# A change to a kernel

A Trainium2 kernel in raw Bass. Each change is traced through the code before it is run; then its result is given, and at the end why.

## The inputs

From the reference program:

~~~python
D_MODEL = 1024
BATCH = 1
SEQ = 512
DEPTH = 2
DA_HEADS = 4
DA_QK_DIM = 64
DA_V_DIM = 2 * DA_QK_DIM
DA_QK_WIDTH = DA_HEADS * 2 * DA_QK_DIM
DA_WIDTH = DA_HEADS * DA_V_DIM
ROPE_THETA = 500000.0
ROT_DIM = DA_QK_DIM // 4
Q_BLOCK = 128
HG_HEADS = 4
HG_K_DIM = 128
HG_V_DIM = 128
HG_K_WIDTH = HG_HEADS * HG_K_DIM
HG_V_WIDTH = HG_HEADS * HG_V_DIM
HG_CHUNK = 64
FFN_HIDDEN = -(-8 * D_MODEL // (3 * 256)) * 256
NORM_EPS = 1e-6
IN_SIZES = (DA_QK_WIDTH, DA_QK_WIDTH, DA_WIDTH,
            HG_K_WIDTH, HG_K_WIDTH, HG_K_WIDTH, HG_V_WIDTH, HG_V_WIDTH,
            D_MODEL, D_MODEL)
IN_WIDTH = sum(IN_SIZES)
D_MIX = D_MODEL
HEAD_DIM = 64
D_SC = D_MIX // 4
D_ATT = D_MIX // 2
D_CC = D_MIX // 4
N_Q_HEADS = D_ATT // HEAD_DIM
N_KV_HEADS = 2
GQA_GROUP = N_Q_HEADS // N_KV_HEADS
SC_WIDTH = 3
CC_WIDTH = 31
WINDOW = 128
BLOCK = 128
ROPE_THETA_2 = 10000.0
D_FF = 2816
LN_EPS = 1e-5
ALPHA = (2.0 * DEPTH) ** 0.25
BETA = (8.0 * DEPTH) ** -0.25
def setup_inputs(seed=0):
    out = dict(first_inputs(seed))
    for name, value in second_inputs(seed + 1).items():
        if name != "x":
            out[name + "_2"] = value
    return out
def setup_inputs(seed=0):
    import zlib
    import numpy as np
    out = dict(_drawn_inputs(seed))
    spreads = {}
    factors = {'da_norm': 4.342,
     'hg_norm': 6.102,
     'ffn_norm': 2.739,
     'attn_sink_2': 8.0,
     'cc_conv_b_2': 8.0,
     'cc_ln_g_2': 8.0,
     'cc_ln_b_2': 8.0}
    for name, (base, spread) in spreads.items():
        noise = np.random.default_rng([zlib.crc32(name.encode()), seed]).standard_normal(out[name].shape)
        drawn = base * np.exp(spread * noise) if base else spread * noise
        out[name] = __import__('jax').numpy.asarray(drawn.astype(out[name].dtype))
    for name, factor in factors.items():
        out[name] = (out[name] * factor).astype(out[name].dtype)
    return out
~~~

## The kernel

This version passes the check below. Parts that the changes do not touch are left out, as marked.

~~~python
import itertools
import math
from contextlib import ExitStack
import numpy as np
import concourse.bass as bass
from concourse import mybir
F32 = mybir.dt.float32
F32R = mybir.dt.float32r
U8 = mybir.dt.uint8
I32 = mybir.dt.int32
ALU = mybir.AluOpType
ACT = mybir.ActivationFunctionType
AXX = mybir.AxisListType.X
P = 128
D_MODEL = 1024
SEQ = 512
DEPTH = 2
KT = D_MODEL // P
FF = 2816
FT = FF // P
CHUNK = 8
DOWN_ROWS = FT - CHUNK
DOWN_ORDER = (4, 5, 6, 7, 0, 1, 2, 3)
IN_ORDER = tuple(range(KT))
HEADS = 4
QB = SEQ // P
EPS = 1e-6
LN_EPS = 1e-5
ALPHA = (2.0 * DEPTH) ** 0.25
ROPE_THETA = 500000.0
ROPE_THETA_2 = 10000.0
DA_SCALE = 64 ** -0.5
Z_FLOOR = -40.0
GATE_FLOOR = -80.0
LEVELS = (64, 32, 16, 8, 4, 2, 1)
N_PROJ, N_AB, N_WO, N_GU, N_DOWN = 48, 8, 8, 2 * FT, FT
CH1 = N_PROJ + N_AB + N_WO + N_GU + N_DOWN
# ... lines 38 to 44 stand in the diff
SCRATCH_ROW = 10
HALF = SEQ // 2
N_IN2, N_OUT2 = 16, 8
CH2 = 2 * (N_GU + N_DOWN) + N_IN2 + N_OUT2
T_Q, T_K, T_V, T_BQ, T_FF, T_FB, T_BI, T_BG, N_T = range(0, 36, 4)
T_GATES = (T_V, T_FB, T_BI, T_FF)
T_HEAD = (T_FF, T_FB, T_Q, T_K, T_BI, T_V, T_BQ, T_BG)
N_HEAD = len(T_HEAD)
PARTNER = [m + 8 if m < 8 else m - 8 if m < 16 else m for m in range(32)]
N_FILL = 10
LAST_GATES = ((2, 0), (3, 0), (2, 1), (3, 1), (2, 2), (3, 2), (0, 3), (1, 3), (2, 3), (3, 3))
def fill_chunk(h, c):
    return N_HEAD + N_FILL * h + c
def is_gate(h, c):
    return h == HEADS - 1 or c >= N_HEAD
def fill_row(h, c):
    if h == HEADS - 1:
        gate, head = LAST_GATES[c]
        return T_GATES[gate] + head
    if c < N_HEAD:
        return T_HEAD[c] + h + 1
    return T_GATES[c - N_HEAD] + h
def fill_tiles():
    return [fill_row(h, c) + (N_T if is_gate(h, c) else 0) for h in range(HEADS) for c in range(N_FILL)]
T2_SB, T2_SC, T2_SH, T2_Q, T2_K, T2_V, T2_CA, T2_CG = 0, 2, 4, 6, 10, 11, 12, 14
HEAD_DIMS = [*range(0, 16), *range(32, 48), *range(16, 32), *range(48, 64)]
HEAD_PAIRS = [h for t in range(4) for h in (t, t + 4)]
PARTNER2 = [m + 16 if m < 16 else m - 16 for m in range(32)]
CC_TAPS = 31
IN_TILES = (12, 14, 13, 15, 6, 10, 11, 7, 8, 2, 4, 9, 3, 5, 0, 1)
N_FIRST = 7
SIGMOID_CHUNKS = (1, 3)
PAIRS = 16
MIXED = ((2, 4), (3, 5), (10, 11), (12, 13), (14, 15), (6, 7), (8, 9), (0, 1))
MIX_ORDER = (2, 3, 4, 0, 1, 6, 7, 5)
FILLS2 = ((5, 0, 0), (2, 1, 1)) + ((2, 1, 2), (2, 1, 1)) * 7
def chunks_done_before(p):
    now = [sum(sum(f) for f in FILLS2[:q]) // CHUNK for q in (max(p - 1, 0), p)]
    return range(N_FIRST + now[0], N_FIRST + now[1])
SC_TAPS = 3
def quads(f):
    return FT // 2 - PLAIN_TURNS[f]
def quad_chunks(f):
    return 4 * quads(f)
def quad_blocks(f):
    return PRODUCTS * quads(f)
def token_splits(f):
    return 6 if f < N_SCALED else 4
def scaled_tiles(f):
    return KT if f < N_SCALED else 0
def weight_sums(f):
    return 4 * quads(f)
def earlier(f, count):
    return sum(count(g) for g in PLAIN_TURNS if g < f)
C_AN, C_FN, C_DN, C_HN, C_LBF, C_LBB, C_LAM, C_LI, C_OLI = 0, 8, 16, 20, 24, 28, 32, 36, 37
C_FIN = 38
NP1 = C_FIN + KT
C2_G = (0, 16, 32)
C2_B = (8, 24, 40)
C2_SW = 48
C2_CW = C2_SW + 2 * SC_TAPS
C2_CB = C2_CW + 2 * CC_TAPS
C2_CG = C2_CB + 2
# ... lines 108 to 124 left out
def build(nc, a_parked, a_x, a_wts, a_par1, a_par2, a_pos, a_c1, a_m1, a_c2, a_out):
    ctx = ExitStack()
    with ctx:
# ... lines 128 to 144 left out
        hid_hi = place("hid_hi", [P, FT, SEQ], F32R, at=m_base)
        hid_lo = place("hid_lo", [P, FT, SEQ], F32R, at=m_base + FT * 2 * KB)
# ... lines 147 to 203 left out
        early_lo = place("early_lo", [P, KT, SEQ], F32R, at=m_base + (FT + SCRATCH_ROW) * 2 * KB)
        early = place("early", [P, KT, SEQ], at=m_base + (FT + SCRATCH_ROW) * 2 * KB)
        N1 = early[:, 0:4, HALF:]
        xn = [place(f"x_normalized{i}", [P, 4, SEQ], at=m_base + (FT * i + SCRATCH_ROW + KT) * 2 * KB) for i in range(2)]
        rstd_ff = place("rstd_ff", [P, SEQ], at=m_base + (FT + SCRATCH_ROW - 1) * 2 * KB)
# ... lines 209 to 279 left out
        s_whi = sem("w_hi_ready")
        s_wlo_pool = sem("w_lo_by_pool_ready")
        s_wlo = sem("w_lo_ready")
        s_used = sem("chunk_used")
# ... lines 284 to 408 left out
        e_used = sem("block_used")
# ... lines 410 to 435 left out
        def token_done(f, i):
            return earlier(f, token_splits) + earlier(f, quad_blocks) + i + 1
# ... lines 438 to 451 left out
        def used(f, b):
            return earlier(f, quad_blocks) + b + 1
# ... lines 454 to 461 left out
        def parked(f):
            before = sum(16 * (KT if g < DEPTH else 2 if g < N_SCALED else 1) for g in PLAIN_TURNS if g <= f)
# ... lines 464 to 466 left out
        PARKED_FOR_ATTENTION = 16 * KT + (back(0) if 0 in PLAIN_TURNS else 0)
# ... lines 468 to 486 left out
        def _(eng):
# ... lines 488 to 511 left out
            def load_quads(f, c0):
# ... lines 513 to 537 left out
                eng.wait_ge(e_lo, block_done(f, quad_blocks(f) - 1))
# ... lines 539 to 541 left out
            for f in PLAIN_TURNS:
                gu = quad_pairs(f)
                load_pairs(start, gu + 2 * PLAIN_TURNS[f])
                load_quads(f, (gu + 2 * PLAIN_TURNS[f]) * 2)
# ... lines 546 to 552 left out
        def _(eng):
# ... lines 554 to 556 left out
            def split_hi(pair, s):
                eng.wait_ge(s_raw[s], (pair + 1) * 16)
                eng.wait_ge(s_used, pair * 2 + s + 1)
                act(w_hi[:, s].rearrange("p a b -> p (a b)"), raw[:, s, :], ACT.Copy).then_inc(s_whi, 1)
            def split_pairs(pair0, n):
                with eng.Fori(0, n) as j:
                    for s in range(2):
                        split_hi(pair0 + j + 1, s)
            def split_chunk(c):
                split_hi(c // 2, c % 2)
            def h_hi_of(version, i, k, gain):
                eng.wait_ge(s_xr, 8 * version + i + 1)
                act(h_hi[:, k, :], x[:, k, :], ACT.Copy, scale=gain(k)).then_inc(s_hhi, 1)
            def square(source, value, i, k):
                eng.wait_ge(source, value)
                act(squared[i][:], x[:, k, :], ACT.Square).then_inc(s_sq, 1)
            def next_stage(version, c0, order, gain, park=False):
                for i, k in enumerate(order):
                    split_chunk(c0 + i + 2)
                    h_hi_of(version, i, k, gain)
                    square(s_xr, 8 * version + i + 1, i, k)
                    if park:
                        eng.dma_start(a_parked[:, k, :], x[:, k, :]).then_inc(s_park, 16)
            def rstd_of(n, bank, width, eps_col, out=rstd):
                eng.wait_ge(s_squ, n + 1)
                act(lnt[:], bank[:], ACT.Ln, bias=epsc[:, eps_col:eps_col + 1], scale=1.0 / width)
                eng.drain()
                act(out[:], lnt[:], ACT.Exp, scale=-0.5).then_inc(s_rstd, 1)
            def statistics(n, pair, out=rstd):
                split_hi(pair + 1, 0)
                rstd_of(n, ps[7], D_MODEL, 0, out)
                split_hi(pair + 1, 1)
            def gate_up(pair0, f, scaled, folded=None):
                def turn(j, splits=((1, 0), (1, 1)), later=((1, 0), (1, 1)), folded=None):
                    for t in range(2):
                        pair = pair0 + j * 2 + t
                        n = f * FT + j * 2 + t
                        for d, s in later if t else splits:
                            split_hi(pair + d, s)
                        if scaled:
                            eng.wait_ge(s_tg, n + 1)
                            act(stg[t][:], stg[t][:], ACT.Silu).then_inc(s_silu, 1)
                        elif folded is not None and t == 0:
                            eng.wait_ge(s_fg, folded + 1)
                            act(stg[0][:], stg[0][:], ACT.Silu, bias=folded_sums[:, 1:2]).then_inc(s_silu, 1)
                        else:
                            eng.wait_ge(s_used, pair * 2 + 3)
                            act(stg[t][:], ps[2 * t][:], ACT.Silu).then_inc(s_silu, 1)
                        eng.wait_ge(s_hidf, n + 1)
                        act(row(hid_hi, j * 2 + t), stg[t][:], ACT.Copy).then_inc(s_hidh, 1)
                eng.preload_act_table_set("silu_and_others")
                if f in PLAIN_TURNS:
                    if scaled:
                        turn(0, ())
                    else:
                        turn(0, ((2, 0),), ((1, 1),), folded)
                    quad_turns(f, pair0, scaled)
                else:
                    if scaled:
                        turn(0, ())
                    else:
                        turn(0, ((2, 0),), ((1, 1),), folded)
                    with eng.Fori(1, FT // 2) as j:
                        turn(j)
                eng.preload_act_table_set("natural_log_exp_and_others")
            def quad_turns(f, pair0, scaled):
                plain, n_quads = PLAIN_TURNS[f], quads(f)
                def plain_silu(p):
                    t = p % 2
                    if scaled:
                        eng.wait_ge(s_tg, f * FT + p + 1)
                        act(stg[t][:], stg[t][:], ACT.Silu).then_inc(s_silu, 1)
                    else:
                        eng.wait_ge(s_used, (pair0 + p) * 2 + 3)
                        act(stg[t][:], ps[2 * t][:], ACT.Silu).then_inc(s_silu, 1)
                def plain_hidden(p):
                    eng.wait_ge(s_hidf, f * FT + p + 1)
                    act(hid_hi[:, p, :], stg[p % 2][:], ACT.Copy).then_inc(s_hidh, 1)
                def token_hi(n, out, src):
                    eng.wait_ge(e_sum, token_sums_done(f, n))
                    act(out, src, ACT.Copy).then_inc(e_hi, 1)
                def sums_hi():
                    token_hi(3, T2_hi[:], T2[:])
                    token_hi(1, early_hi[:, 0:4, HALF:], N1)
                    token_hi(2, N3_hi[:], N3[:])
                    token_hi(4, N4_hi[:], N4[:])
                def normalized_hi():
                    eng.wait_ge(e_sum, scaled_done(f, KT))
                    act(early_hi[:, 0:4, 0:HALF], xn[0][:, :, 0:HALF], ACT.Copy).then_inc(e_hi, 1)
                    act(early_hi[:, 4:8, :], xn[1][:], ACT.Copy).then_inc(e_hi, 1)
                def block_hi(b, src):
                    act(flat(quad_w(b)[0]), src, ACT.Copy).then_inc(e_hi, 1)
                def a11_hi(q):
                    eng.wait_ge(s_raw[0], 16 * (pair0 + 2 * plain + q + 1))
                    block_hi(PRODUCTS * q, raw[:, 0, :])
                def s2_hi(q):
                    eng.wait_ge(e_sum, s2_done(f, q))
                    block_hi(PRODUCTS * q + 1, raw[:, 0, :])
                def s1_hi(q):
                    eng.wait_ge(e_sum, s1_done(f, q))
                    block_hi(PRODUCTS * q + 2, S1[:])
                def second_silu(q):
                    eng.wait_ge(e_ev, ev_done(f, q, TAKE_C12))
                    act(up_s1, up_s1, ACT.Silu).then_inc(e_act, 1)
                def hidden_hi(q):
                    row0 = 2 * (plain + q)
                    eng.wait_ge(e_ev, ev_done(f, q, TIMES1))
                    act(hid_hi[:, row0:row0 + 2, :], gates[:], ACT.Copy).then_inc(s_hidh, 2)
                for p in range(2, 2 * plain - 1):
                    split_hi(pair0 + p + 1, 0)
                    if scaled and p == 2:
                        if f == N_SCALED - 1:
                            eng.wait_ge(e_sum, scaled_done(f, KT))
                            for i in range(2):
                                eng.dma_start(a_parked[:, 4 * i:4 * i + 4, :], xn[i][:]).then_inc(s_park, 16)
                        normalized_hi()
                    elif p == (3 if scaled else 2):
                        sums_hi()
                    split_hi(pair0 + p + 1, 1)
                    plain_silu(p)
                    plain_hidden(p)
                p = 2 * plain - 1
                c0 = (pair0 + 2 * plain) * 2
                eng.wait_ge(s_used, c0 + 1)
                a11_hi(0)
                s2_hi(0)
                plain_silu(p)
                eng.wait_ge(s_used, c0 + 2)
                s1_hi(0)
                plain_hidden(p)
                eng.drain()
                eng.sem_inc(s_whi, quad_chunks(f))
                eng.sem_inc(s_silu, quad_chunks(f) // 2)
                for q in range(n_quads):
                    b = PRODUCTS * q
                    if q:
                        eng.wait_ge(e_used, used(f, b - 1))
                        s1_hi(q)
                        second_silu(q - 1)
                    eng.wait_ge(e_sum, s3_done(f, q))
                    eng.wait_ge(e_used, used(f, b))
                    if q == 0:
                        eng.sem_inc(s_used, quad_chunks(f))
                        eng.wait_ge(e_lo, block_done(f, 0))
                        tiles, columns = (slice(0, KT), slice(0, SEQ)) if scaled else (slice(0, 4), slice(HALF, SEQ))
                        for to, of in ((h_hi, early_hi), (h_lo, early_lo)):
                            eng.dma_start(to[:, tiles, columns].bitcast(F32), of[:, tiles, columns].bitcast(F32)).then_inc(e_copy, 16)
                    block_hi(b + 3, S3[:])
                    if q:
                        eng.wait_ge(e_ev, ev_done(f, q - 1, TIMES0))
                    act(up_s0, halves(ps[0]), ACT.Copy).then_inc(e_act, 1)
                    eng.wait_ge(s_raw[1], 16 * (pair0 + 2 * plain + q + 1))
                    eng.wait_ge(e_used, used(f, b + 1))
                    block_hi(b + 4, raw[:, 1, :])
                    if q:
                        if q == EARLY_QUADS:
                            eng.wait_ge(e_copy, copies_done(f))
                        hidden_hi(q - 1)
                    eng.wait_ge(e_a22, loads_done(f, q))
                    eng.wait_ge(e_used, used(f, b + 2))
                    block_hi(b + 5, A22[:])
                    eng.wait_ge(e_sum, s4_done(f, q))
                    eng.wait_ge(e_used, used(f, b + 3))
                    block_hi(b + 6, raw[:, 1, :])
                    eng.wait_ge(e_used, used(f, b + 4))
                    if q < n_quads - 1:
                        a11_hi(q + 1)
                    else:
                        split_hi(pair0 + FT, 0)
                    eng.wait_ge(s_hidl, f * FT + 2 * (plain + q))
                    act(gate_s0, halves(ps[0]), ACT.Silu).then_inc(e_act, 1)
                    if q < n_quads - 1:
                        eng.wait_ge(e_used, used(f, b + 5))
                        s2_hi(q + 1)
                    else:
                        eng.wait_ge(e_used, used(f, b + 6))
                        split_hi(pair0 + FT, 1)
                eng.dma_start(x[:], a_parked).then_inc(s_park, 16)
                second_silu(n_quads - 1)
                hidden_hi(n_quads - 1)
            def first_high(k):
                eng.wait_ge(s_x[k], 16)
                act(h_hi[:, k, :], x[:, k, :], ACT.Copy, scale=par(par1, 0, C_AN + k)).then_inc(s_hhi, 1)
            eng.preload_act_table_set("natural_log_exp_and_others")
            for L in range(DEPTH):
                p_proj, p_ab, p_wo, p_gu, p_down = layer1(L)
                if L == 0:
                    half_k = CHUNK // 2
                    eng.wait_ge(s_half, 16)
                    act(w_hi[:, 0, 0:half_k].rearrange("p a b -> p (a b)"), raw[:, 0, 0:half_k * P],
                        ACT.Copy).then_inc(s_halfh, 1)
                    eng.wait_ge(s_first, 16)
                    for k in range(3):
                        first_high(k)
                    eng.wait_ge(s_raw[0], 16)
                    eng.wait_ge(s_used, 1)
                    act(w_hi[:, 0, half_k:].rearrange("p a b -> p (a b)"), raw[:, 0, half_k * P:],
                        ACT.Copy).then_inc(s_whi, 1)
                    for k in range(3, 6):
                        first_high(k)
                    split_hi(0, 1)
                    for k in range(6, KT):
                        first_high(k)
                    for k in range(KT):
                        square(s_x[k], 16, k, k)
                        if k == 5:
                            split_hi(1, 0)
                    eng.wait_ge(s_pre, 1)
                    act(small[:, 16:32], small[:, 0:16], ACT.Exp).then_inc(s_sin, 1)
                    split_hi(1, 1)
                    eng.wait_ge(s_eps, 32)
                    rstd_of(0, ps[7], D_MODEL, 0)
                    split_hi(2, 0)
                else:
                    statistics(2 * L, p_proj)
                def front_exp(h):
                    hh = L * HEADS + h
                    eng.wait_ge(g_zc, hh + 1)
                    act(KKs[h % 2][:], ZC[:], ACT.Exp, scale=-1.0).then_inc(g_e1, 1)
                def front_logs(h):
                    hh = L * HEADS + h
                    eng.wait_ge(g_an, hh + 1)
                    act(G2[:], G2[:], ACT.Ln)
                    act(BEs[h % 2][:], BEs[h % 2][:], ACT.Ln).then_inc(g_ln, 1)
                def front_k(h):
                    hh = L * HEADS + h
                    eng.wait_ge(g_zl, hh + 1)
                    act(KKs[h % 2][:], ZC[:], ACT.Exp, scale=-1.0).then_inc(g_k0, 1)
                def decays(h, i):
                    hh = L * HEADS + h
                    eng.wait_ge(g_D, hh * 7 + i + 1)
                    if i >= 2:
                        eng.wait_ge(g_Dp, hh * 5 + i - 1)
                    act(DEs[i % 2][:], DEs[i % 2][:], ACT.Exp).then_inc(g_E, 1)
                def rstd_from(bank, out, done):
                    act(out[:], bank[:], ACT.Ln, bias=epsc[:, 0:1], scale=1.0 / P)
                    eng.drain()
                    act(out[:], out[:], ACT.Exp, scale=-0.5).then_inc(done, 1)
                def late_rstd(h):
                    hh = L * HEADS + h
                    eng.wait_ge(g_ost, hh + 1)
                    rstd_from(ps[6], rstdh, g_ors)
                def late_high(h):
# ... lines 800 to 810 left out
                if L:
                    split_hi(p_proj + 2, 0)
                    front_logs(0)
                    split_hi(p_proj + 2, 1)
                else:
                    split_hi(p_proj + 2, 1)
                    front_logs(0)
                front_k(0)
                split_hi(p_proj + 3, 0)
                split_hi(p_proj + 3, 1)
                split_hi(p_proj + 4, 0)
                decays(0, 0)
                decays(0, 1)
                split_hi(p_proj + 4, 1)
                for h in range(HEADS):
                    hh = L * HEADS + h
                    more = h < HEADS - 1
                    def split_next(c):
                        n = fill_chunk(h, c) + 2
                        split_hi(p_proj + n // 2, n % 2)
# ... lines 831 to 925 left out
                def merge(j, end):
                    for s in range(2):
                        split_hi(p_ab + j + 1, s)
                        if s == 0:
                            merge_gates(j, 1)
                        elif not end:
# ... lines 932 to 940 left out
                next_stage(2 * L + 1, p_wo * 2, IN_ORDER, lambda k: par(par1, L, C_FN + k), L in PLAIN_TURNS)
                statistics(2 * L + 1, p_gu, rstd_ff if L in PLAIN_TURNS else rstd)
# ... lines 943 to 950 left out
            def layer_norm(i, L, c0, order, park=False):
# ... lines 952 to 972 left out
                for j in range(KT + 1):
# ... lines 974 to 988 left out
                    elif j == 5 and to_matmul:
# ... lines 990 to 995 left out
            for L in range(DEPTH):
                p_gu1, p_down1, p_in, p_out, p_gu2, p_down2 = layer2(L)
                if L == 0:
                    statistics(4, p_gu1, rstd_ff if 2 in PLAIN_TURNS else rstd)
# ... lines 1000 to 1094 left out
        def _(eng):
# ... lines 1096 to 1140 left out
            if 2 not in PLAIN_TURNS:
# ... lines 1142 to 1182 left out
        def _(eng):
            tt, ts, stt = eng.tensor_tensor, eng.tensor_scalar, eng.scalar_tensor_tensor
            for s in (s_wlo, s_used, s_bank, s_pair, s_ab):
                eng.sem_inc(s, 2)
            eng.sem_inc(s_xr, 8)
            def split_lo(pair, s):
                eng.wait_ge(s_whi, pair * 2 + s + 1)
                tt(w_lo[:, s].rearrange("p a b -> p (a b)"), raw[:, s, :],
                   w_hi[:, s].rearrange("p a b -> p (a b)").bitcast(F32), ALU.subtract).then_inc(s_wlo, 1)
            def split_chunk(c):
                split_lo(c // 2, c % 2)
            def h_lo_of(hv, i, k, gain):
                eng.wait_ge(s_hhi, 8 * hv + i + 1)
                stt(h_lo[:, k, :], x[:, k, :], gain(k), h_hi[:, k, :].bitcast(F32),
                    ALU.mult, ALU.subtract).then_inc(s_hlo, 1)
            def next_stage(c0, order, bank, hv, gain):
                for i, k in enumerate(order):
                    eng.wait_ge(s_used, c0 + i + 3)
                    tt(x[:, k, :], x[:, k, :], bank(k)[:], ALU.add).then_inc(s_xr, 1)
                    split_chunk(c0 + i + 2)
                    h_lo_of(hv, i, k, gain)
            def down_rows(pair0):
                with eng.Fori(0, DOWN_ROWS // 2) as j:
                    for s in range(2):
                        split_lo(pair0 + j + 1, s)
            def gate_up(pair0, f, n_rstd=None, folded=False):
                scaled = n_rstd is not None
                scale = rstd_ff if f in PLAIN_TURNS else rstd
                def turn(j, t, splits=((1, 0), (1, 1)), folded=False, last_sum=None):
                    pair = pair0 + j * 2 + t
                    n = f * FT + j * 2 + t
                    for d, s in splits:
                        split_lo(pair + d, s)
                    eng.wait_ge(s_used, pair * 2 + 4)
                    up = ps[2 * t + 1][:]
                    if scaled:
                        eng.wait_ge(s_rstd, n_rstd)
                        tt(stg[t][:], ps[2 * t][:], scale[:], ALU.mult).then_inc(s_tg, 1)
                        tt(stg[2 + t][:], ps[2 * t + 1][:], scale[:], ALU.mult).then_inc(s_pair, 1)
                        up = stg[2 + t][:]
                        eng.drain()
                    eng.wait_ge(s_silu, n + 1)
                    if folded:
                        eng.drain()
                        done = stt(stg[0][:], stg[2][:], folded_sums[:, 3:4], stg[0][:], ALU.add, ALU.mult)
                    else:
                        done = tt(stg[t][:], stg[t][:], up, ALU.mult)
                    done.then_inc(s_hidf, 1)
                    if not scaled:
                        eng.drain()
                        eng.sem_inc(s_pair, 1)
                    if last_sum:
                        last_sum()
                    eng.wait_ge(s_hidh, n + 1)
                    tt(row(hid_lo, j * 2 + t), stg[t][:], row(hid_hi, j * 2 + t).bitcast(F32),
                       ALU.subtract).then_inc(s_hidl, 1)
                if f in PLAIN_TURNS:
                    quad_turns(f, pair0, scaled, turn)
                else:
                    if folded:
                        turn(0, 0, ((2, 0),), True)
                        turn(0, 1, ((1, 1),))
                    with eng.Fori(1 if folded else 0, FT // 2) as j:
                        turn(j, 0)
                        turn(j, 1)
            def quad_turns(f, pair0, scaled, turn):
                plain, n_quads = PLAIN_TURNS[f], quads(f)
                def normalize(k):
                    gain = par(par1, f, C_FN + k) if f < DEPTH else par(par1, 0, C_FIN + k)
                    stt(xn[k // 4][:, k % 4, :], x[:, k, :], gain, rstd_ff[:], ALU.mult, ALU.mult).then_inc(e_sum, 1)
                b1, b2 = xn if scaled else (x[:, 0:4, :], x[:, 4:8, :])
                def n1_sum():
                    tt(N1, b1[:, :, 0:HALF], b1[:, :, HALF:], ALU.subtract).then_inc(e_sum, 1)
                def n3_sum():
                    tt(N3[:], b1[:, :, HALF:], b2[:, :, HALF:], ALU.subtract).then_inc(e_sum, 1)
                def t2_sum():
                    eng.wait_ge(e_sum, token_sums_done(f, 1))
                    tt(T2[:], b2[:, :, HALF:], N1, ALU.add).then_inc(e_sum, 1)
                def n4_sum():
                    eng.wait_ge(e_sum, token_sums_done(f, 3))
                    tt(N4[:], b2[:, :, 0:HALF], T2[:], ALU.subtract).then_inc(e_sum, 1)
                def token_lo(i, lo, src, hi):
                    eng.wait_ge(e_hi, token_done(f, i))
                    tt(lo, src, hi.bitcast(F32), ALU.subtract).then_inc(e_lo, 1)
                def normalized_lo():
                    token_lo(0, early_lo[:, 0:4, 0:HALF], xn[0][:, :, 0:HALF], early_hi[:, 0:4, 0:HALF])
                    token_lo(1, early_lo[:, 4:8, :], xn[1][:], early_hi[:, 4:8, :])
                i0 = token_splits(f) - 4
                def first_sums_lo():
                    token_lo(i0, T2_lo[:], T2[:], T2_hi[:])
                    token_lo(i0 + 1, early_lo[:, 0:4, HALF:], N1, early_hi[:, 0:4, HALF:])
                    token_lo(i0 + 2, N3_lo[:], N3[:], N3_hi[:])
                def last_sum_lo():
                    token_lo(i0 + 3, N4_lo[:], N4[:], N4_hi[:])
                def block_lo(b, src):
                    hi, lo = quad_w(b)
                    eng.wait_ge(e_hi, block_done(f, b))
                    tt(flat(lo), src, flat(hi).bitcast(F32), ALU.subtract).then_inc(e_lo, 1)
                def s3(q):
                    eng.wait_ge(e_a21, loads_done(f, q))
                    eng.wait_ge(s_raw[0], 16 * (pair0 + 2 * plain + q + 1))
                    if q:
                        eng.wait_ge(e_lo, block_done(f, PRODUCTS * (q - 1) + 3))
                    tt(S3[:], raw[:, 0, :], S1[:], ALU.add).then_inc(e_sum, 1)
                def s1(q):
                    eng.wait_ge(e_a22, loads_done(f, q))
                    eng.wait_ge(e_sum, s3_done(f, q))
                    tt(S1[:], S1[:], A22[:], ALU.add).then_inc(e_sum, 1)
                def s2(q):
                    eng.wait_ge(e_lo, block_done(f, PRODUCTS * q))
                    eng.wait_ge(e_sum, s1_done(f, q))
                    tt(raw[:, 0, :], raw[:, 0, :], S1[:], ALU.add).then_inc(e_sum, 1)
                def c12(q):
                    eng.wait_ge(e_used, used(f, PRODUCTS * q + 6))
                    tt(up_s1, halves(ps[2]), up_s1, ALU.subtract).then_inc(e_ev, 1)
                def second_product(q):
                    eng.wait_ge(e_act, act_done(f, q, SILU1))
                    tt(gate_s1, gate_s1, up_s1, ALU.mult).then_inc(e_ev, 1)
                def hidden_lo(q):
                    row0 = 2 * (plain + q)
                    eng.wait_ge(s_hidh, f * FT + row0 + 2)
                    tt(hid_lo[:, row0:row0 + 2, :], gates[:], hid_hi[:, row0:row0 + 2, :].bitcast(F32),
                       ALU.subtract).then_inc(s_hidl, 2)
                if scaled:
                    turn(0, 0)
                    normalize(0)
                    normalize(1)
                    split_lo(pair0 + 2, 0)
                    for k in range(2, 6):
                        normalize(k)
                    split_lo(pair0 + 2, 1)
                    turn(0, 1, ())
                    normalize(6)
                    normalize(7)
                    split_lo(pair0 + 3, 0)
# ... lines 1318 to 1321 left out
                    split_lo(pair0 + 3, 1)
                    turn(1, 0, ())
                    n4_sum()
                    split_lo(pair0 + 4, 0)
                    normalized_lo()
                    split_lo(pair0 + 4, 1)
                    turn(1, 1, ())
                    split_lo(pair0 + 5, 0)
                    first_sums_lo()
                    split_lo(pair0 + 5, 1)
                    turn(2, 0, ())
                    last_sum_lo()
                else:
                    turn(0, 0, ((2, 0),), True)
                    n1_sum()
                    n3_sum()
                    turn(0, 1, ((1, 1),))
                    t2_sum()
                    n4_sum()
                    split_lo(pair0 + 3, 0)
                    first_sums_lo()
                    last_sum_lo()
                    split_lo(pair0 + 3, 1)
                    turn(1, 0, ())
                s3(0)
                s1(0)
                block_lo(0, raw[:, 0, :])
                s2(0)
                block_lo(1, raw[:, 0, :])
                turn(plain - 1, 1, (), False, lambda: block_lo(2, S1[:]))
                eng.drain()
                eng.sem_inc(s_wlo, quad_chunks(f))
                eng.sem_inc(s_pair, quad_chunks(f) // 2)
                eng.sem_inc(s_hidf, quad_chunks(f) // 2)
                if scaled:
                    eng.sem_inc(s_tg, quad_chunks(f) // 2)
                for q in range(n_quads):
                    b = PRODUCTS * q
                    if q:
                        c12(q - 1)
                        block_lo(b + 2, S1[:])
                        second_product(q - 1)
                    block_lo(b + 3, S3[:])
                    eng.wait_ge(e_used, used(f, b + 1))
                    eng.wait_ge(e_act, act_done(f, q, C1))
                    if q:
                        eng.wait_ge(e_ev, ev_done(f, q - 1, TIMES1))
                    tt(up_s1, halves(ps[1]), up_s0, ALU.subtract).then_inc(e_ev, 1)
                    block_lo(b + 4, raw[:, 1, :])
                    eng.wait_ge(e_lo, block_done(f, b + 4))
                    tt(raw[:, 1, :], raw[:, 0, :], raw[:, 1, :], ALU.add).then_inc(e_sum, 1)
                    if q:
                        hidden_lo(q - 1)
                    eng.wait_ge(e_used, used(f, b + 2))
                    eng.wait_ge(s_hidl, f * FT + 2 * (plain + q))
                    tt(gate_s1, halves(ps[2]), up_s0, ALU.add).then_inc(e_ev, 1)
                    block_lo(b + 5, A22[:])
                    eng.wait_ge(e_used, used(f, b + 3))
                    eng.wait_ge(e_ev, ev_done(f, q, TAKE_W))
                    tt(gate_s1, halves(ps[1]), gate_s1, ALU.subtract).then_inc(e_ev, 1)
                    block_lo(b + 6, raw[:, 1, :])
                    if q < n_quads - 1:
                        s3(q + 1)
                        s1(q + 1)
                        block_lo(b + 7, raw[:, 0, :])
                        s2(q + 1)
                    else:
                        split_lo(pair0 + FT, 0)
                    eng.wait_ge(e_used, used(f, b + 5))
                    tt(up_s0, halves(ps[1]), up_s0, ALU.subtract).then_inc(e_ev, 1)
                    if q < n_quads - 1:
                        block_lo(b + 8, raw[:, 0, :])
                    eng.wait_ge(e_act, act_done(f, q, SILU0))
                    eng.wait_ge(e_ev, ev_done(f, q, TAKE_C21))
                    tt(gate_s0, gate_s0, up_s0, ALU.mult).then_inc(e_ev, 1)
                c12(n_quads - 1)
                split_lo(pair0 + FT, 1)
                second_product(n_quads - 1)
                hidden_lo(n_quads - 1)
                eng.wait_ge(s_park, back(f))
            def x_lo(hv, i, k):
                eng.wait_ge(s_hhi, 8 * hv + i + 1)
                tt(h_lo[:, k, :], x[:, k, :], h_hi[:, k, :].bitcast(F32), ALU.subtract).then_inc(s_hlo, 1)
            def bounds():
                tt(small[:, 16:24], par1[:, 0, C_LBF:C_LBF + 8], par1[:, 1, C_LBF:C_LBF + 8], ALU.max)
                eng.drain()
                tt(small[:, 0:8], par1[:, 0, C_LBF:C_LBF + 8], small[:, 16:24], ALU.subtract)
                tt(small[:, 8:16], par1[:, 1, C_LBF:C_LBF + 8], small[:, 16:24], ALU.subtract)
                eng.drain()
                eng.sem_inc(s_pre, 1)
            def bounds_out():
                eng.wait_ge(s_sin, 1)
                tt(small[:, 0:8], small[:, 16:24], small[:, 24:32], ALU.add)
                eng.drain()
                eng.reciprocal(small[:, 0:8], small[:, 0:8])
                eng.drain()
                tt(small[:, 16:24], small[:, 16:24], small[:, 0:8], ALU.mult)
                tt(small[:, 24:32], small[:, 24:32], small[:, 0:8], ALU.mult)
                eng.drain()
                tt(small[:, 24:32], small[:, 16:24], small[:, 24:32], ALU.add)
                eng.memset(par1[:, 0, C_LBF:C_LBF + 8], 0.0)
                eng.drain()
                tt(par1[:, 1, C_LBF:C_LBF + 8], small[:, 24:32], small[:, 16:24], ALU.subtract)
                eng.drain()
            def turns():
                eng.wait_ge(s_pos, 16)
                eng.wait_ge(s_eps, 32)
                eng.tensor_copy(sq[1][:], sq[0][:].bitcast(I32))
                eng.drain()
                ts(angle[0][:], sq[1][:], epsc[:, 2:3], None, ALU.mult)
                eng.drain()
                magic = 12582912.0
                ts(angle[1][:], angle[0][:], float(np.float32(1 / (2 * math.pi))), magic, ALU.mult, ALU.add)
                eng.drain()
                ts(angle[1][:], angle[1][:], -magic, None, ALU.add)
                eng.drain()
            def angles():
                c1 = 6.28125
                c2 = 2029 / 2 ** 20
                for c in (c1, c2, 2 * math.pi - c1 - c2):
                    stt(angle[0][:], angle[1][:], -float(np.float32(c)), angle[0][:], ALU.mult, ALU.add)
                    eng.drain()
                lim = 3.1415925
                ts(angle[2][:], angle[0][:], lim, -lim, ALU.min, ALU.max)
                eng.drain()
                stt(angle[3][:], angle[2][:], -1.0, angle[2][:], ALU.mult, ALU.max)
                eng.drain()
                ts(angle[3][:], angle[3][:], -1.0, math.pi / 2, ALU.mult, ALU.add)
                eng.drain()
                eng.sem_inc(s_pre, 1)
            for L in range(DEPTH):
                p_proj, p_ab, p_wo, p_gu, p_down = layer1(L)
                if L == 0:
                    half_k = CHUNK // 2
                    eng.wait_ge(s_halfh, 1)
                    tt(w_lo[:, 0, 0:half_k].rearrange("p a b -> p (a b)"), raw[:, 0, 0:half_k * P],
                       w_hi[:, 0, 0:half_k].rearrange("p a b -> p (a b)").bitcast(F32), ALU.subtract).then_inc(s_halfl, 1)
                    eng.wait_ge(s_first, 16)
# ... lines 1460 to 1466 left out
                    split_lo(0, 1)
                    bounds()
                    split_lo(1, 0)
                    turns()
                    split_lo(1, 1)
# ... lines 1472 to 1537 left out
                if L:
                    split_lo(p_proj + 1, 0)
# ... lines 1540 to 1542 left out
                if L:
                    split_lo(p_proj + 1, 1)
# ... lines 1545 to 1550 left out
                split_lo(p_proj + 2, 0)
                first(1, 0)
                front_sums(0)
                split_lo(p_proj + 2, 1)
# ... lines 1555 to 1560 left out
                split_lo(p_proj + 3, 0)
# ... lines 1562 to 1564 left out
                split_lo(p_proj + 3, 1)
# ... lines 1566 to 1569 left out
                split_lo(p_proj + 4, 0)
# ... lines 1571 to 1590 left out
                split_lo(p_proj + 4, 1)
# ... lines 1592 to 1602 left out
                for h in range(HEADS):
# ... lines 1604 to 1631 left out
                    def split_next(c):
                        n = fill_chunk(h, c) + 2
                        split_lo(p_proj + n // 2, n % 2)
# ... lines 1635 to 1740 left out
                with eng.Fori(0, N_AB // 2) as j:
                    for s in range(2):
# ... lines 1743 to 1747 left out
                        split_lo(p_ab + j + 1, s)
# ... lines 1749 to 1757 left out
            def layer_norm(i, L, c0, order, evacuate, hv, folded_to=()):
# ... lines 1759 to 1783 left out
                for j, k in enumerate(order):
                    if j == 0 and n == 0 and 2 not in PLAIN_TURNS:
# ... lines 1786 to 1795 left out
                    elif j == 3:
# ... lines 1797 to 1799 left out
                    elif 4 <= j < KT - 1:
# ... lines 1801 to 1816 left out
                for j in range(KT + 2):
# ... lines 1818 to 1824 left out
                    elif j == 7 and to_matmul:
# ... lines 1826 to 1841 left out
            for L in range(DEPTH):
# ... lines 1843 to 1929 left out
                for p in range(PAIRS + 1):
# ... lines 1931 to 1944 left out
                    elif p == 10:
                        short_tap(0, 1)
                        short_tap(0, 2)
                    elif p == 14:
# ... lines 1949 to 1983 left out
        def _(eng):
# ... lines 1985 to 2029 left out
            def seven(f):
                def product(b, bank, hi, lo, fresh):
# ... lines 2032 to 2040 left out
                    last.then_inc(e_used, 1)
                plain = PLAIN_TURNS[f]
                for q in range(quads(f)):
# ... lines 2044 to 2050 left out
                    else:
                        eng.wait_ge(s_pair, f * FT + 2 * plain + 1)
# ... lines 2053 to 2058 left out
                    else:
                        eng.wait_ge(s_pair, f * FT + 2 * plain + 2)
# ... lines 2061 to 2068 left out
            def gate_up(pair0, f, first, folded=False):
                def turn(j, t):
                    pair = pair0 + j * 2 + t
                    eng.wait_ge(s_pair, f * FT + j * 2 + t + 1)
# ... lines 2073 to 2075 left out
                eng.wait_ge(s_pair, f * FT + 1)
# ... lines 2077 to 2079 left out
                if f in PLAIN_TURNS:
                    for j in range(1, PLAIN_TURNS[f]):
# ... lines 2082 to 2084 left out
                else:
                    with eng.Fori(1, FT // 2) as j:
                        turn(j, 0)
                        turn(j, 1)
            def down(pair0, f, centre=None):
                eng.wait_ge(s_pair, FT * (f + 1) + 1)
                def turn(j, first):
                    for s in range(2):
                        eng.wait_ge(s_wlo, (pair0 + j) * 2 + s + 3)
                        hi, lo = row(hid_hi, j * 2 + s), row(hid_lo, j * 2 + s)
                        for n in DOWN_ORDER:
                            if first and s == 0 and n == 0 and f in PLAIN_TURNS:
                                eng.wait_ge(e_act, act_done(f, quads(f) - 1, SILU0))
                                eng.wait_ge(e_ev, ev_done(f, quads(f) - 1, TAKE_C12))
                            if first and s == 0 and n == 2:
                                eng.wait_ge(s_pair, FT * (f + 1) + 2)
                            last = three(ps[n][:], s, n, hi, lo, first and s == 0, False)
                        last.then_inc(s_used, 1)
                eng.wait_ge(s_hidl, FT * (f + 1) - 2)
                turn(0, True)
                hold(eng, 1, s_hidl, FT * (f + 1))
# ... lines 2106 to 2337 left out
            def folded_pair(i, L, c, order, bank_free):
                n = 3 * L + i
                def step(s, q, j):
# ... lines 2341 to 2346 left out
                    elif s == 1:
# ... lines 2348 to 2361 left out
            for L in range(DEPTH):
                p_gu1, p_down1, p_in, p_out, p_gu2, p_down2 = layer2(L)
                h1 = 8 * (6 + 3 * L)
                def folded_gate_up(i, l, pair0, h, f, order):
# ... lines 2366 to 2369 left out
                    eng.wait_ge(s_pair, f * FT + 2)
# ... lines 2371 to 2531 left out
def feed_forward(f, w_gu, w_down):
    gu = by_output(w_gu).reshape(2, FT, P, CHUNK, P).transpose(1, 0, 2, 3, 4)
    if f in PLAIN_TURNS:
        rows = 2 * PLAIN_TURNS[f]
# ... lines 2536 to 2538 left out
    rows = w_down.reshape(FT, P, KT, P)
# ... lines 2540 to 2607 left out
~~~

## The check

Each version is built for the chip and then run in the instruction-level simulator with its race detector on. The run must end, and the outputs must be finite and agree with the reference within bounds. A version can fail by a data race, a semaphore race, a deadlock, NaN or inf, wrong values, a read of memory that it has not written, or a refusal by the build. The simulator fills memory that was never written with NaN and refuses most reads of bytes that still belong to an earlier tile.

## Change 1, to the kernel above

~~~diff
--- before.py
+++ after.py
@@ -38,7 +38,7 @@
 CENTRED = (0, 3, 1, 2, 4, 5, 6, 7)
 N_CENTRE = 2
 N_PLAIN = 3
-PLAIN_TURNS = {3: 2, 4: 2, 5: 2}
+PLAIN_TURNS = {0: 3, 1: 3, 2: 3, 3: 2, 4: 2, 5: 2}
 PRODUCTS = 7
 N_SCALED = 3
 EARLY_QUADS = 3
~~~

### Trace

1. One hunk, one line: `PLAIN_TURNS` gains keys 0, 1 and 2, each with value 3. It touches every `f in PLAIN_TURNS` test: quad turns for the two first-layer feed-forwards and the first feed-forward of the second program, parking of `x`, `rstd_ff`, `xn`, `early*`, the counts behind e_sum, e_hi, e_lo, e_used and s_park, and the weight layout in `feed_forward`.

2. Counts. `quads(f)` is 11 - 3 = 8 for f = 0..2 and still 9 for 3..5. `quad_chunks` is 32, so 12 plain chunks plus 32 give 44 = 2*FT. ACT adds `sem_inc(s_used, 32)`, `sem_inc(s_whi, 32)`, s_silu 16. Vector adds s_wlo 32, s_pair 16, s_hidf 16, and s_tg 16 when scaled. With six plain rows each row-counting semaphore gains 22, and s_hidh and s_hidl gain 6 + 2*8 = 22. Later thresholds `f * FT + ...` therefore keep their meaning.

3. Can the start deadlock? Vector's scaled branch is written out by hand: turns (0,0), (0,1), (1,0), (1,1), (2,0), then `turn(plain - 1, 1, ...)`. With plain = 3 the last is (2,1), so rows 0..5 occur once each. ACT: `turn(0, ())` makes pair0+2, then `range(2, 5)` runs p = 2, 3, 4 with splits of pairs +3, +4, +5, and p = 5 is separate. Vector's splits +1 to +5 match.

4. Interleaving at p = 2: ACT splits (+3,0), then waits `scaled_done(f, KT)`. Vector has done `normalize(0)` to `normalize(7)` before its `split_lo(pair0 + 3, 0)`, needing nothing later from ACT. ACT then splits (+3,1), and vector's turn(1,0) feeds `plain_silu(2)`. At p = 3 `sums_hi` needs `n4_sum`, which vector runs before `split_lo(pair0 + 4, 0)`. `normalized_lo` needs e_hi from p = 2. `first_sums_lo` follows (+5,0), which ACT reaches at p = 4 after `sums_hi`. No cycle appears.

5. Token order on e_hi: normalized parts 0 and 1, then T2, N1, N3, N4. Vector uses `i0 = token_splits(f) - 4` = 2 and the same order, so each wait meets its own increment. Lines 1318 to 1321, with the remaining early sums, are left out.

6. Do scratch rows collide with hidden rows? `early_lo` starts at row 22 + 10 = 32, which is hid_lo row 10, and covers hid_lo rows 10..17. `rstd_ff` is row 31, hid_lo row 9. `xn` takes hid_hi 18..21 and hid_lo 18..21. Plain rows are 0..5. The first quad rows are 6,7, then 8,9; row 9 of hid_lo is written by `hidden_lo(1)`, after `turn(2,1)`, the last reader of rstd_ff on the same engine. Rows 10,11 come from `hidden_hi(2)` at q = 3, exactly where `q == EARLY_QUADS` waits for `copies_done(f)`. That point also follows `used(f, b + 1)`, so quad 2's products are over. SCRATCH_ROW 10 fits plain = 3; early_hi's placement is left out.

7. Does the copy into h_hi and h_lo overwrite operands in use? It comes after `eng.wait_ge(e_used, used(f, b))` with q = 0. The Trainium skill says matmuls complete in program order, so the plain pairs reading h are finished. When scaled, all KT tiles are copied, replacing the unnormalized h. `e_lo` block_done(f, 0) covers the tokens' low parts.

8. Parking. For f = 0, 1 `next_stage` issues each store after `square` waited on that tile's s_xr. For f = 2 ACT waits scaled_done and stores xn in two DMAs, agreeing with `2 if g < N_SCALED`; f = 0, 1 agree with KT stores. The DMA page requires a completion wait between dependent DMAs: vector ends with `wait_ge(s_park, back(f))`, and `parked(f)` exists for the other side, but its wait lies in omitted lines. `PARKED_FOR_ATTENTION` already allows for key 0.

9. PSUM handover: `seven` waits s_pair for f*22 + 7 and + 8. With the initial 2, these mean rows 4 and 5 are evacuated; scaled turns increment on the second bank's read, after the first bank's read in the same queue. The down pass waits SILU0 and TAKE_C12 before the remaining banks.

10. Values: scaled quads consume `xn`, already multiplied by gain and rstd_ff, so their plain SiLU without scale is consistent; the plain rows scale by rstd_ff. In-place `early_lo` over N1 is read and written elementwise. The extra additions cost modest error.

11. Nothing printed fails. The riskiest access is `hidden_hi(2)` over the early rows, closed by `eng.wait_ge(e_copy, copies_done(f))` at q = 3. Omitted placements and park waits leave a residual chance of a race. The forecast is a pass.

Verdict before the run: it passes the check (chance of passing: 75 in 100).

### Result

The version failed with a data race.

~~~text
RaceCondition: Single-core race (core 0)
WRITE(w_hi_53) without proper synchronization with prior op READ(w_hi_53) which is PE instruction #3531, but this WRITE is only synchronized with PE instructions through #3529.
Prior Instruction I-16813 :  PE Matmult out=[dt.float32@ps1_set:[[512, 128], [1, 256]]] in=[dt.float32r@N4_lo_121_set:[[1024, 128], [1, 256]], dt.float32r@w_hi_53_set:[[2048, 128], [1, 128]]] start_tensor_calc=False stop_tensor_calc=False tile_size=(128, 128) tile_position=(0, 0) 
Current Instruction I-1891 : ACT Activation wait:S[chunk_used]>=109 out=[dt.float32r@w_hi_53_set:[[2048, 128], [1, 1024]]] in=[dt.float32@raw_52_set:[[2048, 128], [1, 1024]], 0, 1, 0] func=ActivationFunctionType.Copy  update:S[w_hi_ready]++1
~~~

## Trying a fix

ACT's write into `w_hi` waits for `chunk_used` 109, that is `pair * 2 + s + 1` with pair 54 and s 0: `split_hi(pair0 + FT, 0)` in the last quad of f = 0. `sem_inc(s_used, quad_chunks(f))` satisfied that wait at q = 0, so only `used(f, b + 4)` guards the slot. The message's PE read multiplies `N4_lo`, likely the `A22` product, block b + 5. `block_hi` waits for the block three earlier, so the blocks likely rotate over three slots, multiples of three in `w_hi` slot 0. Nine quads end with b = 56, and slot 0's last block is 60 = b + 4. The changed line gives eight: b = 49, and block 54 = b + 5 still reads slot 0. The split needs `used(f, b + 5)`. Slot 1 already waits for `used(f, b + 6)`, and `split_lo` follows through `s_whi`. Waiting here keeps three plain turns.

~~~diff
--- before.py
+++ after.py
@@ -723,4 +723,5 @@
                         a11_hi(q + 1)
                     else:
+                        eng.wait_ge(e_used, used(f, b + 5))
                         split_hi(pair0 + FT, 0)
                     eng.wait_ge(s_hidl, f * FT + 2 * (plain + q))
~~~

The wait puts slot 0's last reader before the split for eight quads and is harmless for nine. Block b + 5 needs the weight split made earlier by ACT and `TAKE_C22`, which the vector engine issues before `split_lo(pair0 + FT, 0)`, so no cycle should arise unless a left-out PE wait asks for `SILU0`. No count changes. The main risk is a second fault in the scaled path, in placements or park waits that are left out. Chance of passing: 77 in 100.

The patched version passed the check.

The run confirms that the reported race is gone and that no other fault shows in the simulator; the patched version was not run on a chip. The patch cures the fault. The rotation that the try calls likely follows from the printed opening waits; the pairing of `N4_lo` with `A22` rests on left-out lines. For f = 3 to 5 the wait is more order than needed. The split and the `gate_s0` SiLU can no longer overlap block b + 5.

## Why change 1 failed

The rule is that a slot may be overwritten only after its last reader. The opening lines fix the slots: block 0 follows `eng.wait_ge(s_used, c0 + 1)`, block 1 has no chunk wait and so takes the third buffer, and block 2 follows `c0 + 2`. Nine quads end on a multiple of three blocks, so `used(f, b + 4)` protected slot 0.

A chip could give wrong values: the Trainium skill's architecture overview calls unsynchronised access by two engines a real hazard.

The trace in hindsight. No step visited the hand-over at the end of the quads, `eng.wait_ge(e_used, used(f, b + 4))` followed by `split_hi(pair0 + FT, 0)`. Step 2 found 8 quads instead of 9, then checked only that the semaphore totals still add up. Those totals are right, but they say nothing about which slot the last blocks read.

It was assumed that the closing waits do not depend on the number of quads. Taking 7*8 = 56 blocks modulo 3 gives 2, against 0 for 63.

The same early reuse threatened the low half through `split_lo(pair0 + FT, 0)`, a pair that is not in the message. In the patched version it follows the new wait, because its own wait on `s_whi` counts ACT's split. Step 11's "Nothing printed fails" is therefore false, and its riskiest access, `hidden_hi(2)`, was the wrong place.

To carry over. When a change alters how many blocks pass through rotating buffers, take the new total modulo the buffer count and recheck which last block each closing overwrite must wait for. A semaphore topped up in bulk no longer proves that its slot is free to a wait that the top-up itself satisfied.
